# A change to a kernel

A Trainium2 kernel in raw Bass. Each change is traced through the code before it is run; then its result is given, and at the end why.

## The inputs

From the reference program:

~~~python
D_MODEL = 1024
BATCH = 1
SEQ = 1024
DEPTH = 2
N_EVEN = (DEPTH + 1) // 2
N_ODD = DEPTH // 2
NORM_EPS = 1e-5
GLA_HEADS = 4
GLA_DK = 64
GLA_DV = 128
GLA_KEY = GLA_HEADS * GLA_DK
GLA_VAL = GLA_HEADS * GLA_DV
GLA_GATE_RANK = 16
GLA_GATE_NORMALIZER = 16.0
GLA_CHUNK = 64
RWKV_HEADS = 8
RWKV_HEAD = 64
RWKV_W = RWKV_HEADS * RWKV_HEAD
RWKV_DECAY_RANK = 64
RWKV_A_RANK = 64
RWKV_LN_EPS = 64e-5
RWKV_SHIFT = 3 * RWKV_W + RWKV_DECAY_RANK + RWKV_A_RANK
MIX0 = GLA_VAL + RWKV_W
SPLIT0 = [GLA_KEY, 2 * GLA_KEY, 2 * GLA_KEY + GLA_VAL,
          2 * GLA_KEY + GLA_VAL + GLA_GATE_RANK,
          2 * GLA_KEY + GLA_VAL + GLA_GATE_RANK + RWKV_SHIFT]
IN0 = 2 * GLA_KEY + GLA_VAL + GLA_GATE_RANK + RWKV_SHIFT + MIX0
SPLIT_RWKV = [RWKV_W, 2 * RWKV_W, 3 * RWKV_W, 3 * RWKV_W + RWKV_DECAY_RANK]
SWA_Q_HEADS = 16
SWA_KV_HEADS = 4
SWA_GROUP = SWA_Q_HEADS // SWA_KV_HEADS
SWA_HEAD = 64
WINDOW = 128
ROPE_DIMS = SWA_HEAD // 4
ROPE_THETA = 500000.0
def setup_inputs(seed: int = 0) -> dict:
    key = jax.random.key(seed)
    ks = jax.random.split(key, 24)
    f32 = jnp.float32
    nrm = lambda k, s: jax.random.normal(k, s, f32)
    return {
        "x": nrm(ks[0], (BATCH, SEQ, D_MODEL)),
        "norm_w": 1.0 + 0.02 * nrm(ks[1], (DEPTH, D_MODEL)),
        "w_in0": nrm(ks[2], (N_EVEN, D_MODEL, IN0)) * D_MODEL ** -0.5,
        "gla_gk_up": nrm(ks[3], (N_EVEN, GLA_GATE_RANK, GLA_KEY)) * GLA_GATE_RANK ** -0.5,
        "gla_gk_bias": 0.1 * nrm(ks[4], (N_EVEN, GLA_KEY)),
        "gla_norm_w": 1.0 + 0.02 * nrm(ks[5], (N_EVEN, GLA_DV)),
        "rwkv_mu": jax.random.uniform(ks[6], (N_EVEN, RWKV_SHIFT), f32),
        "rwkv_w0": jax.random.uniform(ks[7], (N_EVEN, RWKV_W), f32, -4.0, 1.0),
        "rwkv_w_up": nrm(ks[8], (N_EVEN, RWKV_DECAY_RANK, RWKV_W)) * 0.5 * RWKV_DECAY_RANK ** -0.5,
        "rwkv_a0": 0.2 * nrm(ks[9], (N_EVEN, RWKV_W)),
        "rwkv_a_up": nrm(ks[10], (N_EVEN, RWKV_A_RANK, RWKV_W)) * 0.5 * RWKV_A_RANK ** -0.5,
        "rwkv_k_k": 0.85 + 0.05 * nrm(ks[11], (N_EVEN, RWKV_W)),
        "rwkv_k_a": 1.0 + 0.05 * nrm(ks[12], (N_EVEN, RWKV_W)),
        "rwkv_r_k": 0.1 * nrm(ks[13], (N_EVEN, RWKV_HEADS, RWKV_HEAD)),
        "rwkv_ln_w": 1.0 + 0.02 * nrm(ks[14], (N_EVEN, RWKV_W)),
        "rwkv_ln_b": 0.02 * nrm(ks[15], (N_EVEN, RWKV_W)),
        "w_out0": nrm(ks[16], (N_EVEN, MIX0, D_MODEL)) * MIX0 ** -0.5,
        "w_in1": nrm(ks[17], (N_ODD, D_MODEL, IN1)) * D_MODEL ** -0.5,
        "b_in1": 0.02 * nrm(ks[18], (N_ODD, SWA_QKV)),
        "attn_sinks": 0.5 * nrm(ks[19], (N_ODD, SWA_Q_HEADS)),
        "w_out1": nrm(ks[20], (N_ODD, MIX1, D_MODEL)) * MIX1 ** -0.5,
        "b_out1": 0.02 * nrm(ks[21], (N_ODD, D_MODEL)),
        "final_norm_w": 1.0 + 0.02 * nrm(ks[22], (D_MODEL,)),
    }
def setup_inputs(seed=0):
    import zlib
    import numpy as np
    out = dict(_drawn_inputs(seed))
    spreads = {}
    factors = {'gla_gk_bias': 3.512,
     'gla_norm_w': 101.02,
     'rwkv_w_up': 3.812,
     'rwkv_k_k': 71.96,
     'rwkv_k_a': 2.891,
     'rwkv_ln_w': 128.466,
     'rwkv_ln_b': 118.995,
     'b_in1': 106.64,
     'attn_sinks': 200.0,
     'b_out1': 47.891,
     'final_norm_w': 22.606,
     'rwkv_r_k': 8.0,
     'w_in1': 4.582,
     'w_out1': 4.341}
    for name, (base, spread) in spreads.items():
        noise = np.random.default_rng([zlib.crc32(name.encode()), seed]).standard_normal(out[name].shape)
        drawn = base * np.exp(spread * noise) if base else spread * noise
        out[name] = __import__('jax').numpy.asarray(drawn.astype(out[name].dtype))
    for name, factor in factors.items():
        out[name] = (out[name] * factor).astype(out[name].dtype)
    return out
~~~

## The kernel

This version passes the check below. Parts that the changes do not touch are left out, as marked.

~~~python
import math
from contextlib import ExitStack
import concourse.bass as bass
from concourse import mybir
F = mybir.dt.float32
FR = mybir.dt.float32r
I32 = mybir.dt.int32
ALU = mybir.AluOpType
ACT = mybir.ActivationFunctionType
AX = mybir.AxisListType
ds = bass.ds
P = 128
# ... lines 13 to 18 left out
HB = 512
PAIRS = 4
# ... lines 21 to 44 left out
def trunk(nc, x, w0t, wup, gkup, wout0, w1t, wv1, bv1, wout1, par, bout1, fnorm, ident_d, istack_d, bdones_d,
          maska_d, scan_d, maskd_d, maskb_d, cos_d, sin_d, band_d, out):
    root = ExitStack()
    with root:
# ... lines 49 to 53 left out
        banks = root.enter_context(nc.psum_tensor("ps", [P, 8, HB], F))
        PS = [banks[:, i, :] for i in range(8)]
        par_sb = sb("par", [P, NPAR])
        ident = sb("ident", [P, P])
# ... lines 58 to 67 left out
        rows = {n: sem("rows_" + n) for n in ("done", "added", "normed")}
# ... lines 69 to 71 left out
        def norm_transpose(rows, normed, scratch, high, low, norm_name, load=None, extra_load=None,
# ... lines 73 to 83 left out
            with nc.Block() as block:
                @block.sync
                def _(sp):
                    if rows is not None:
                        for t in range(TT):
                            sp.dma_start(rows[:, t, :], load[:, t, :]).then_inc(row_in[t], 16)
# ... lines 90 to 92 left out
                def _(pool):
# ... lines 94 to 96 left out
                def _(act):
                    act.wait_ge(eps_set, again + 1)
                    for t in range(TT if rows is not None else 0):
# ... lines 100 to 102 left out
                        act.activation(scratch, rows[:, t, :], ACT.Square, accum_out=ms[:, t:t + 1]).then_inc(squared, 1)
# ... lines 104 to 106 left out
                    for g in range(2 * TT):
                        half, k = divmod(g, KT)
                        act.wait_ge(turned, g0 + g + 1)
                        act.activation(high[:, k, half * HB:(half + 1) * HB], PS[g % 4][:], ACT.Copy,
                                       scale=col(norm_name, k)).then_inc(kept_act, 1)
                @block.vector
                def _(dve):
                    dve.memset(eps, EPS).then_inc(eps_set, 1)
                    for t in range(TT if rows is not None else 0):
# ... lines 116 to 118 left out
                        dve.tensor_scalar(normed[:, t, :], rows[:, t, :], rs[:, t:t + 1], None, ALU.mult).then_inc(scaled, 1)
                        if t == 3:
                            dve.wait_ge(const_in, 16 * 3)
                    for g in range(2 * TT):
                        half, k = divmod(g, KT)
                        cols = slice(half * HB, (half + 1) * HB)
# ... lines 125 to 129 left out
                def _(pe):
                    pe.wait_ge(const_in, 16 * 3)
                    for g in range(16):
                        half, k = divmod(g, KT)
                        if g % KT == 0 and rows is not None:
# ... lines 135 to 137 left out
                        for j in range(4):
                            last = pe.transpose(PS[g % 4][:, j * P:(j + 1) * P],
                                                normed[:, 4 * half + j, k * P:(k + 1) * P], ident[:])
# ... lines 141 to 150 left out
        with layer0:
# ... lines 152 to 162 left out
            with half1:
# ... lines 164 to 180 left out
                with nc.Block() as block:
                    @block.sync
                    def _(sp):
                        sp.dma_start(par_sb[:], par).then_inc(const_in, 16)
                        sp.dma_start(ident[:], ident_d).then_inc(const_in, 16)
# ... lines 186 to 195 left out
            with loop:
                chunks0(nc, sb, sem, loop, banks, AR, BK, VT, QK, GV, G, GG, small, ident, istack, maska_d, maskd_d,
# ... lines 198 to 204 left out
            mix_and_out_project(nc, sem, PS, AR, VT, SG, bdones, col, small,
                                x.rearrange("(t p) d -> p t d", p=P), ar_tiles, bk_tiles, H1, VQ, SQ, wo_in, row_in,
                                row_turn(), next_loads, rms, TT, rows, h1_dram, h1_out)
        layer1 = ExitStack()
        with layer1:
# ... lines 210 to 245 left out
            attend(nc, sb, sem, layer1, staged, WH, WL, KH, KL, PS, QT, KTT, V1, SG1, band, band_in, small, col, ident,
# ... lines 247 to 249 left out
            out_project(nc, sem, PS, SG1, WH, WL, WOH, WOL, QT, (BO, FN), (bout1, fnorm), small, SIN[:],
                        out.rearrange("(t p) d -> p t d", p=P), split, rms, 2 * TT, rows, row_in, turn)
def project0(nc, sem, PS, HNH, HNL, WA, WBK, WRAW, WH, WL, parts, wup_sb, xw, gk_sb, gkup, gate_row, gate_dram,
# ... lines 253 to 287 left out
    with nc.Block() as block:
        @block.sync
        def _(sp):
# ... lines 291 to 306 left out
        def _(pool):
# ... lines 308 to 319 left out
        def _(pe):
            def tile(n, par):
# ... lines 322 to 324 left out
                for h in range(2):
                    cols = slice(h * HB, (h + 1) * HB)
# ... lines 327 to 329 left out
            def low_rank(p):
# ... lines 331 to 333 left out
                for j in range(2):
                    for h in range(2):
                        last = pe.matmul(PS[4 + 2 * j + h][:], wup_sb[:, (PAIRS * j + p) * P:(PAIRS * j + p + 1) * P],
                                         xw[:, h * HB:(h + 1) * HB], start=True, stop=True)
# ... lines 338 to 343 left out
            for p in range(PAIRS):
                for j in range(3):
                    if p or j:
                        tile(3 * p + j + 1, (3 * p + j + 1) % 2)
                    if j == 1:
                        pe.wait_ge(kk_sq, p + 1)
                        pe.wait_ge(low_kept, 2 * p + 1)
                        for h in range(2):
                            last = pe.matmul(PS[4 + h][:], bdones[:], sq[:, h * HB:(h + 1) * HB], start=True, stop=True)
# ... lines 353 to 359 left out
            for j in range(GP):
                for h in range(2):
                    last = pe.matmul(PS[4 + 2 * j + h][:], gk_sb[:, j * P:(j + 1) * P], mixd[0:16, h * HB:(h + 1) * HB],
# ... lines 363 to 369 left out
        def _(act):
            def keep(n, dst, func, **kw):
                act.wait_ge(tile_done, n + 1)
                for h in range(2):
                    ins = act.activation(dst[:, h * HB:(h + 1) * HB], tile_bank[n % 2][h][:], func, **kw)
                ins.then_inc(tile_kept, 1)
            def keep_raw(n):
                if n >= 2:
                    act.wait_ge(mixed, n - 1)
                keep(n, RAW[:, n % 2, 1:T + 1], ACT.Copy)
# ... lines 380 to 383 left out
            for p in range(PAIRS):
# ... lines 385 to 388 left out
                for j, bias in enumerate(("w0", "a0")):
                    act.wait_ge(low_done, 2 * p + j + 1)
                    for h in range(2):
                        ins = act.activation((sw, sa)[j][:, h * HB:(h + 1) * HB], PS[4 + 2 * j + h][:], ACT.Sigmoid,
# ... lines 393 to 405 left out
                for h in range(2):
                    ins = act.activation(nrm[:, h * HB:(h + 1) * HB], PS[4 + h][:], ACT.Sqrt)
# ... lines 408 to 412 left out
            for h in range(2):
                ins = act.activation(mixd[0:16, h * HB:(h + 1) * HB], tile_bank[W0_GLOW % 2][h][0:16, :], ACT.Copy)
# ... lines 415 to 417 left out
            for j in range(GP):
                z = (nrm, cum)[j]
                act.wait_ge(gz_done, j + 1)
                for h in range(2):
                    ins = act.activation(z[:, h * HB:(h + 1) * HB], PS[4 + 2 * j + h][:], ACT.Identity, bias=col("gk_bias", j))
                ins.then_inc(gz_kept, 1)
            for j in range(GP):
                l = (e2, sw)[j]
                keep(W0_GLA + j, QK[:, 0, j, :], ACT.Copy, scale=GLA_SCALE)
# ... lines 427 to 436 left out
            for j in range(2, 4):
                keep(W0_GLA + j, QK[:, 1, j % 2, :], ACT.Copy)
            act.wait_ge(g_scaled, 4)
            for j in range(4):
                keep(W0_GLA + 4 + j, GV[:, j, :], ACT.Copy)
            for j in range(KT):
                if j:
                    act.wait_ge(gate_out, 16 * j)
                keep(W0_GATE + j, gate_row, ACT.Silu)
# ... lines 446 to 448 left out
        def _(dve):
# ... lines 450 to 518 left out
def chunks0(nc, sb, sem, ctx, banks, AR, BK, VT, QK, GV, G, GG, small, ident, istack, maska_d, maskd_d, maskb_d,
# ... lines 520 to 523 left out
    HEADS = 2 * PAIRS
    JOIN = LEVELS - 2
    B = C // 2
    QTR = [(e, b, slice(e * C + b * B, e * C + (b + 1) * B)) for e in range(2) for b in range(2)]
    def half(i):
        return slice(i * C, (i + 1) * C)
    def flat(b):
        return b[:].rearrange("p h t -> p (h t)")
# ... lines 532 to 541 left out
    near = buf("near", [P, LEVELS, B], I32)
    first = buf("first", [P, C], I32)
    eye = buf("eye", [P, B])
    BA = [buf(f"BA{i}", [P, 2, PAIRS, 2, C]) for i in range(2)]
    AK = [buf(f"AK{i}", [P, 2, PAIRS, 2, C]) for i in range(2)]
    TM = [shared(HEADS, B) for _ in range(JOIN + 1)]
    X, T21 = shared(HEADS, B), shared(HEADS, B)
    XT0 = shared(HEADS, C)
    XT = [buf(f"XTL{i}", [P, HEADS, C]) for i in range(2)]
    VS, KS, BT = ([buf(f"{n}{i}", [P, PAIRS, 2, C]) for i in range(2)] for n in ("VS", "KS", "BT"))
    AKV, RR, U = (buf(n, [P, HEADS, C]) for n in ("AKV", "RR", "U"))
    S = [buf(f"S{i}", [P, PAIRS, C]) for i in range(4)]
    SD = buf("SD", [P, PAIRS, C])
    KP, BP = shared(PAIRS, P), shared(PAIRS, P)
    OC, SQ = buf("OC", [P, HEADS, C]), buf("CSQ", [P, HEADS, C])
# ... lines 557 to 565 left out
    bank = [banks[:, i, :] for i in range(8)]
    PAIR, STATE = banks[:, 0:2, :], banks[:, 2:4, :]
    names = ("gate_in masks_in masks_set zeroed presets spare_zero "
             "b_prod a_prod k_prod t_prod x_prod xt_prod x12_prod as_prod u_prod m_prod akv_prod rs_prod o_prod "
             "gls_prod qs_prod go_prod turned "
             "ba_kept x0_kept ga_kept ak_kept tm_kept x_kept xt_kept t21_kept x12_kept rr_kept u_kept s_kept akv_kept "
# ... lines 572 to 584 left out
    def tokens(d, e=None, b=None):
        at = d * P + (0 if e is None else e * C) + (0 if b is None else b * B)
        return slice(at, at + (P if e is None else C if b is None else B))
    with nc.Block() as block:
        @block.sync
        def _(sp):
# ... lines 591 to 595 left out
            for h in range(2):
                n, cols = (h + 1) * ND // 2, slice(h * HB, (h + 1) * HB)
# ... lines 598 to 609 left out
        def _(pool):
# ... lines 611 to 637 left out
            def bonus(d):
                after(pool, "rs_prod", d + 1)
                r = AR[:, 1, :, tokens(d)]
                pool.tensor_tensor(r, r, BK[:, 1, :, tokens(d)], ALU.mult).then_inc(s["rk"], 1)
            pool.wait_ge(gate_out, 16 * KT)
            pool.memset(S[0][:], 0.0)
            pool.memset(GS[0][:], 0.0)
            for b in GA:
                ins = pool.memset(b[:], 0.0)
            ins.then_inc(s["zeroed"], 1)
            pool.wait_ge(s["zeroed"], 1)
            for p in range(ND + 2):
                n, o = p, p - 1
                if 0 <= o < ND:
                    decay_state(2 * o)
                if 0 <= o - 1:
                    square_output(o - 1)
                if n < ND:
                    scale_keys(KP, BK[:, 1], G, n, "k", "k_scaled")
                if 0 <= o - 1:
                    scale_output(o - 1)
                if n < ND:
                    scale_keys(BP, BK[:, 0], G, n, "b", "b_scaled")
                if 0 <= o < ND:
                    decay_state(2 * o + 1)
                    square_gla(o)
                if n < ND:
                    scale_keys(GKP, QK[:, 1], GG, n, "gk", "gk_scaled")
                if 0 <= o < ND:
                    bonus(o)
        @block.tensor
        def _(pe):
            turns = [0]
            def heads():
                return ((a, q, a * PAIRS + q) for q in range(PAIRS) for a in range(2))
            def turn(count, src):
                after(pe, "turn_kept", turns[0])
                turns[0] += 1
                for q in range(count):
                    last = pe.transpose(bank[7][:, q * P:(q + 1) * P], src(q), ident[:])
                last.then_inc(s["turned"], 1)
            def cross(d, left, done):
                for q in range(PAIRS):
                    for e in range(2):
                        for a in range(2):
                            last = pe.matmul(bank[a][half(e), q * P:(q + 1) * P], left[half(a), q, tokens(d, e)],
                                             AR[half(a), :, q, tokens(d, e)], start=True, stop=True)
                last.then_inc(s[done], 1)
            def near_and_gla(d):
                after(pe, "ba_kept", d + 1)
                after(pe, "x0_kept", d + 1)
                for q in range(PAIRS):
                    for e, b, rows in QTR:
                        for a in range(2):
                            pe.matmul(bank[a][rows, q * B:(q + 1) * B], AR[half(a), 0, q, tokens(d, e, b)],
                                      BK[half(a), 0, q, tokens(d, e, b)], start=True, stop=True)
                for j in range(GP):
                    for e in range(2):
                        for a in range(2):
                            last = pe.matmul(bank[a][half(e), P + j * C:P + (j + 1) * C], QK[half(a), 1, j, tokens(d, e)],
                                             QK[half(a), 0, j, tokens(d, e)], start=True, stop=True)
                last.then_inc(s["a_prod"], 1)
            def join(d, l):
                x = TM[0] if l == 1 else X
                if l == 1:
                    after(pe, "ga_kept", d + 1)
                else:
                    after(pe, "x_kept", JOIN * d + l - 1)
                for a, q, h in heads():
                    for e, b, rows in QTR:
                        last = pe.matmul(bank[4][rows, h * B:(h + 1) * B], BA[d % 2][rows, a, q, 0, b * B:(b + 1) * B],
                                         x[rows, h, :], start=True, stop=True)
                last.then_inc(s["t_prod"], 1)
            def extend(d, l):
                xt = XT0 if l == 1 else XT[d % 2]
                after(pe, "tm_kept", JOIN * d + l)
                if l == 1:
                    after(pe, "x12_kept", d)
                    after(pe, "spare_zero", 1)
                else:
                    after(pe, "xt_kept", JOIN * d + l - 1)
                for a, q, h in heads():
                    for e, b, rows in QTR:
                        last = pe.matmul(bank[5][rows, h * B:(h + 1) * B], xt[rows, h, b * B:(b + 1) * B],
                                         TM[l][rows, h, :], start=True, stop=True)
                last.then_inc(s["x_prod"], 1)
                for a, q, h in heads():
                    for e, b, rows in QTR:
                        last = pe.matmul(bank[6][rows, h * C + b * B:h * C + (b + 1) * B], TM[l][rows, h, :],
                                         xt[rows, h, b * B:(b + 1) * B], start=True, stop=True)
                last.then_inc(s["xt_prod"], 1)
            def join_halves(d):
                after(pe, "x_kept", JOIN * (d + 1))
                for a, q, h in heads():
                    for e in range(2):
                        upper, lower = QTR[2 * e][2], QTR[2 * e + 1][2]
                        last = pe.matmul(bank[4][lower, h * B:(h + 1) * B], BA[d % 2][upper, a, q, 0, B:C],
                                         X[upper, h, :], start=True, stop=True)
                last.then_inc(s["t_prod"], 1)
            def extend_halves(d):
                after(pe, "t21_kept", d + 1)
                after(pe, "xt_kept", JOIN * (d + 1))
                for a, q, h in heads():
                    for e in range(2):
                        upper, lower = QTR[2 * e][2], QTR[2 * e + 1][2]
                        last = pe.matmul(bank[6][upper, h * C + B:(h + 1) * C], T21[lower, h, :],
                                         XT[d % 2][lower, h, B:C], start=True, stop=True)
                last.then_inc(s["x12_prod"], 1)
            def read_state(d, e):
                c = 2 * d + e
                after(pe, "s_kept", c)
                if e == 0:
                    after(pe, "akv_kept", d + 1)
                for q in range(PAIRS):
                    for a in range(2):
                        last = pe.matmul(bank[2 + a][half(e), q * C:(q + 1) * C], AR[half(a), 0, q, tokens(d, e)],
                                         S[c % 4][half(a), q, :], start=True, stop=True)
                last.then_inc(s["as_prod"], 1)
            def solve(d, e):
                c = 2 * d + e
                after(pe, "x12_kept", d + 1)
                for a, q, h in heads():
                    last = pe.matmul(bank[2][half(e), h * C:(h + 1) * C], XT[d % 2][half(e), h, :], RR[half(e), h, :],
                                     start=True, stop=True)
                last.then_inc(s["u_prod"], 1)
            def add_keys(d, e):
                after(pe, "rr_kept", 2 * d + e + 1)
                for a, q, h in heads():
                    pe.matmul(bank[3][half(a), q * C:(q + 1) * C], KS[d % 2][half(e), q, a, :], VS[d % 2][half(e), q, a, :],
                              start=(q == 0), stop=False, skip_group_check=True)
            def add_solved(d, e):
                c = 2 * d + e
                after(pe, "u_kept", c + 1)
                for a, q, h in heads():
                    last = pe.matmul(bank[3][half(a), q * C:(q + 1) * C], BT[d % 2][half(e), q, a, :], U[half(e), h, :],
                                     start=False, stop=True, skip_group_check=True)
                last.then_inc(s["m_prod"], 1)
            def state_output(d):
                after(pe, "ak_kept", min(d + 2, ND))
                for q in range(PAIRS):
                    for e in range(2):
                        for a in range(2):
                            last = pe.matmul(bank[a][half(e), q * C:(q + 1) * C], AR[half(a), 1, q, tokens(d, e)],
                                             S[(2 * d + e) % 4][half(a), q, :], start=(q == 0), stop=False,
                                             skip_group_check=True)
                last.then_inc(s["rs_prod"], 1)
            def near_output(d):
                after(pe, "rs_prod", d + 1)
                for a, q, h in heads():
                    for left, right in ((AK[d % 2][:, a, q, 1, :], VS[d % 2][:, q, a, :]),
                                        (BA[d % 2][:, a, q, 1, :], U[:, h, :])):
                        for e in range(2):
                            last = pe.matmul(bank[a][half(e), q * C:(q + 1) * C], left[half(e)], right[half(e)],
                                             start=False, stop=True, skip_group_check=True)
                last.then_inc(s["o_prod"], 1)
            def key_values(d):
                after(pe, "ak_kept", d + 1)
                for a, q, h in heads():
                    for e in range(2):
                        last = pe.matmul(bank[2][half(e), h * C:(h + 1) * C], AK[d % 2][half(e), a, q, 0, :],
                                         VS[d % 2][half(e), q, a, :], start=True, stop=True)
                last.then_inc(s["akv_prod"], 1)
            def gla_state(d):
                after(pe, "ga_kept", min(d + 2, ND))
                after(pe, "o_centred", d)
                after(pe, "turn_kept", turn_no["gk", d])
                for j in range(GP):
                    for e in range(2):
                        for a in range(2):
                            last = pe.matmul(bank[e][half(a), j * P:(j + 1) * P], GKT[half(e), j, half(a)],
                                             GVT[half(e), 2 * j + a, :], start=True, stop=True)
                last.then_inc(s["gls_prod"], 1)
            def gla_state_output(d):
                after(pe, "gs_kept", 2 * d + 2)
                for j in range(GP):
                    for e in range(2):
                        for a in range(2):
                            last = pe.matmul(bank[a][half(e), j * P:(j + 1) * P], QK[half(a), 0, j, tokens(d, e)],
                                             GS[(2 * d + e) % 3][half(a), j, :], start=(j == 0), stop=False,
                                             skip_group_check=True)
                last.then_inc(s["qs_prod"], 1)
            def gla_near_output(d):
                after(pe, "qs_prod", d + 1)
                for j in range(GP):
                    for a in range(2):
                        for e in range(2):
# ... lines 824 to 829 stand in the diff
                n, o = p, p - 1
# ... lines 831 to 857 stand in the diff
                    read_state(o, 1)
# ... lines 859 to 869 stand in the diff
                        after(pe, "ga_kept", 1)
                    cross(n, BK[:, 1], "k_prod")
# ... lines 872 to 877 stand in the diff
                    extend(n, 4)
# ... lines 879 to 902 stand in the diff
        @block.vector
        def _(dve):
            def keep_cross(dst, d, prod, done):
                after(dve, prod, d + 1)
                dve.tensor_tensor(dst[d % 2][:].rearrange("p a q k t -> p a q (k t)"),
                                  PAIR.rearrange("p a (q k) -> p a q k", q=PAIRS),
                                  maska[:].rearrange("p k t -> p (k t)").unsqueeze(1).unsqueeze(1)
                                  .to_broadcast([P, 2, PAIRS, P]), ALU.mult).then_inc(s[done], 1)
            def keep_first_turned(d):
                dve.copy_predicated(XT0[:].rearrange("p (a q) t -> p a q t", a=2),
                                    first[:].unsqueeze(1).unsqueeze(1).to_broadcast([P, 2, PAIRS, C]),
                                    PAIR.rearrange("p a (q k t) -> p a q k t", q=PAIRS, k=2)[:, :, :, 0, :]
                                    ).then_inc(s["x0_kept"], 1)
            def keep_products(d):
                after(dve, "a_prod", d + 1)
                dve.copy_predicated(TM[0][:].rearrange("p (a q) t -> p a q t", a=2),
                                    near[:, 0].unsqueeze(1).unsqueeze(1).to_broadcast([P, 2, PAIRS, B]),
                                    PAIR[:, :, 0:P].rearrange("p a (q t) -> p a q t", q=PAIRS))
                dve.copy_predicated(GA[d % 2][:], maska[:, 1].unsqueeze(1).unsqueeze(1).to_broadcast([P, 2, GP, C]).bitcast(I32),
                                    PAIR[:, :, P:2 * P].rearrange("p a (j t) -> p a j t", j=GP)).then_inc(s["ga_kept"], 1)
            def keep_join(d, l):
                after(dve, "t_prod", (JOIN + 1) * d + l)
                dve.copy_predicated(TM[l][:], near[:, l].unsqueeze(1).to_broadcast([P, HEADS, B]),
                                    bank[4][:, 0:HEADS * B].rearrange("p (h t) -> p h t", h=HEADS)).then_inc(s["tm_kept"], 1)
            def right_side(d, e):
                c = 2 * d + e
                after(dve, "as_prod", c + 1)
                after(dve, "akv_kept", d + 1)
                dve.tensor_tensor(RR[half(e)].rearrange("p (a q) v -> p a (q v)", a=2), STATE[half(e), :, 0:PAIRS * C],
                                  AKV[half(e)].rearrange("p (a q) v -> p a (q v)", a=2), ALU.add).then_inc(s["rr_kept"], 1)
            def new_state(d, e):
                c = 2 * d + e
                after(dve, "m_prod", c + 1)
                after(dve, "s_decayed", c + 1)
                dve.tensor_tensor(S[(c + 1) % 4][:].rearrange("p q v -> p (q v)"), SD[:].rearrange("p q v -> p (q v)"),
                                  bank[3][:, 0:PAIRS * C], ALU.add).then_inc(s["s_kept"], 1)
            def new_gla_state(d):
                after(dve, "gls_prod", d + 1)
                for e in range(2):
                    c = 2 * d + e
                    if e:
                        dve.wait_ge(s["gs_kept"], 2 * d + 1)
                    for j in range(GP):
                        ins = dve.scalar_tensor_tensor(out=GS[(c + 1) % 3][:, j, :], in0=GS[c % 3][:, j, :],
                                                       scalar=GG[:, j, c:c + 1], in1=bank[e][:, j * P:(j + 1) * P],
                                                       op0=ALU.mult, op1=ALU.add)
                    ins.then_inc(s["gs_kept"], 1)
            def centre(d):
                after(dve, "o_prod", d + 1)
                after(dve, "o_scaled", d)
                o = PAIR[:, :, 0:PAIRS * C]
                dve.tensor_reduce(osum, o.rearrange("p a (q v) -> p a q v", q=PAIRS), AX.X, ALU.add
                                  ).then_inc(s["o_summed"], 1)
                dve.wait_ge(s["o_summed"], d + 1)
                dve.scalar_tensor_tensor(out=OC[:].rearrange("p (a q) v -> p a q v", a=2),
                                         in0=osum.rearrange("p (a q) -> p a q", a=2).unsqueeze(3).to_broadcast([P, 2, PAIRS, C]),
                                         scalar=-1.0 / C, in1=o.rearrange("p a (q v) -> p a q v", q=PAIRS),
                                         op0=ALU.mult, op1=ALU.add).then_inc(s["o_centred"], 1)
            def variance(d):
                after(dve, "o_squared", d + 1)
                dve.tensor_reduce(ovar, OQ[:], AX.X, ALU.add).then_inc(s["o_reduced"], 1)
            def invert_output(d):
                after(dve, "o_rooted", d + 1)
                dve.reciprocal(ovar, ovar).then_inc(s["o_inverted"], 1)
            def gla_norm_of(d):
                after(dve, "g_squared", d + 1)
                dve.tensor_reduce(gss, GQ, AX.X, ALU.add).then_inc(s["g_reduced"], 1)
            def scale_gla(d):
                after(dve, "g_rooted", d + 1)
                dve.reciprocal(gss, gss).then_inc(s["g_inverted"], 1)
                dve.wait_ge(s["g_inverted"], d + 1)
                dve.tensor_tensor(GO[:], GO[:], gss.unsqueeze(2).to_broadcast([P, 2 * GP, P]), ALU.mult
                                  ).then_inc(s["g_scaled"], 1)
            def gate_gla(d):
                dve.wait_ge(s["turned"], turn_no["go", d])
                if d == 0:
                    dve.wait_ge(s["gate_in"], 16)
                sg = SG[:, 0:4, tokens(d)]
                dve.scalar_tensor_tensor(out=sg, in0=bank[7][:].rearrange("p (h t) -> p h t", h=2 * GP), scalar=gla_norm,
                                         in1=sg, op0=ALU.mult, op1=ALU.mult).then_inc(s["turn_kept"], 1)
            dve.wait_ge(gate_out, 16 * KT)
            dve.memset(leps, LN_EPS)
            dve.memset(geps, EPS)
            dve.memset(bank[6][:], 0.0).then_inc(s["spare_zero"], 1)
            dve.wait_ge(s["masks_in"], 48)
            dve.tensor_tensor(near[:], maskd[:, :, 0:B], maskd[:, :, B:C], ALU.bitwise_or)
            dve.tensor_tensor(first[:], maskb[:, 0, 0, :], maskb[:, 0, 1, :], ALU.bitwise_or)
            dve.tensor_tensor(eye[:], istack[:, 0:B], istack[:, B:C], ALU.add).then_inc(s["masks_set"], 1)
            dve.wait_ge(s["masks_set"], 1)
            dve.wait_ge(s["presets"], 1)
            dve.wait_ge(s["zeroed"], 1)
            keep_cross(BA, 0, "b_prod", "ba_kept")
            keep_first_turned(0)
            keep_products(0)
            for p in range(ND + 2):
                n, o = p, p - 1
                ahead, back = n < ND, 0 <= o < ND
                if 0 <= o - 1:
                    variance(o - 1)
                if ahead:
                    keep_join(n, 1)
                if back:
                    right_side(o, 0)
                    new_gla_state(o)
                if 0 <= o - 1:
                    invert_output(o - 1)
                if ahead:
                    keep_join(n, 2)
                if back:
                    new_state(o, 0)
                if ahead:
                    keep_join(n, 3)
                if back:
                    right_side(o, 1)
                if ahead:
                    keep_cross(AK, n, "k_prod", "ak_kept")
                if back:
                    gla_norm_of(o)
                if ahead:
                    keep_join(n, 4)
                if back:
                    new_state(o, 1)
                    scale_gla(o)
                    centre(o)
                if n + 1 < ND:
                    keep_cross(BA, n + 1, "b_prod", "ba_kept")
                    keep_first_turned(n + 1)
                if back:
                    gate_gla(o)
                if n + 1 < ND:
                    keep_products(n + 1)
        @block.scalar
        def _(act):
            def keep(dst, src, done):
                act.activation(dst, src, ACT.Copy).then_inc(s[done], 1)
            def keep_turn(dst, name, d):
                act.wait_ge(s["turned"], turn_no[name, d])
                n = GP if name == "gk" else PAIRS
                keep(dst, bank[7][:, 0:n * P], "turn_kept")
            def keep_x(d, l):
                after(act, "x_prod", JOIN * d + l)
                keep(flat(X), bank[5][:, 0:HEADS * B], "x_kept")
                after(act, "xt_prod", JOIN * d + l)
                keep(flat(XT[d % 2]), bank[6][:], "xt_kept")
            def keep_t21(d):
                after(act, "t_prod", (JOIN + 1) * (d + 1))
                keep(flat(T21), bank[4][:, 0:HEADS * B], "t21_kept")
            def keep_x12(d):
                after(act, "x12_prod", d + 1)
                keep(XT[d % 2][:, :, B:C], bank[6][:].rearrange("p (h t) -> p h t", h=HEADS)[:, :, B:C], "x12_kept")
            def keep_solved(d, e):
                after(act, "u_prod", 2 * d + e + 1)
                keep(U[half(e)].rearrange("p h v -> p (h v)"), bank[2][half(e), :], "u_kept")
            def keep_key_values(d):
                after(act, "akv_prod", d + 1)
                keep(flat(AKV), bank[2][:], "akv_kept")
            def keep_gla(d):
                after(act, "go_prod", d + 1)
                keep(GO[:].rearrange("p (j a) v -> p a j v", a=2), PAIR[:, :, 0:GP * P].rearrange("p a (j v) -> p a j v", j=GP), "go_kept")
            def root_gla(d):
                after(act, "g_reduced", d + 1)
                act.activation(gss, gss, ACT.Sqrt, scale=1.0 / P, bias=geps).then_inc(s["g_rooted"], 1)
            def root_output(d):
                after(act, "o_reduced", d + 1)
                act.activation(ovar, ovar, ACT.Sqrt, scale=1.0 / C, bias=leps).then_inc(s["o_rooted"], 1)
            act.wait_ge(gate_out, 16 * KT)
            act.wait_ge(s["masks_set"], 1)
            for b in TM:
                act.activation(b[:], eye[:].unsqueeze(1).to_broadcast([P, HEADS, B]), ACT.Copy)
            act.activation(XT0[:], istack[:].unsqueeze(1).to_broadcast([P, HEADS, C]), ACT.Copy).then_inc(s["presets"], 1)
            for p in range(ND + 2):
                n, o = p, p - 1
                ahead, back = n < ND, 0 <= o < ND
                if 0 <= o - 1:
                    root_output(o - 1)
                if ahead:
                    keep_x(n, 1)
                if back:
                    keep_solved(o, 0)
                if ahead:
                    keep_turn(VS[n % 2][:].rearrange("p q a v -> p (q a v)"), "v", n)
                    keep_x(n, 2)
                    keep_turn(KS[n % 2][:].rearrange("p q a v -> p (q a v)"), "k", n)
                if back:
                    keep_gla(o)
                if 0 <= o - 1:
                    keep_turn(AR[:, 0, :, tokens(o - 1)], "o", o - 1)
                if ahead:
                    keep_x(n, 3)
                if back:
                    keep_solved(o, 1)
                if ahead:
                    keep_turn(BT[n % 2][:].rearrange("p q a v -> p (q a v)"), "b", n)
                    keep_x(n, 4)
                if back:
                    root_gla(o)
                if ahead:
                    keep_turn(GVT[:].rearrange("p h v -> p (h v)"), "gv", n)
                    keep_t21(n)
                    keep_key_values(n)
                    keep_x12(n)
                    keep_turn(GKT[:].rearrange("p j v -> p (j v)"), "gk", n)
def mix_and_out_project(nc, sem, PS, AR, VT, SG, bdones, col, small, x_dram, XR, W, H1, normed_rows, scratch,
                        w_in, row_in, turn, next_loads, rms, r, rows, h1_dram, h1_out):
    names = ("rk summed affine bonus chain gated")
    s = {n: sem("m_" + n) for n in names.split()}
    s.update(rms)
    s.update(rows)
    AHEAD = 3
    ms, sd, rs, eps = small[:, 0:8], small[:, 8:16], small[:, 16:24], small[:, 24:25]
    with nc.Block() as block:
        @block.sync
        def _(sp):
            sp.wait_ge(s["gated"], 2 * PAIRS)
            for t in range(TT):
                sp.dma_start(XR[:, t, :], x_dram[:, t, :]).then_inc(row_in[t], 16)
            next_loads(sp)
            for t in range(TT):
                sp.wait_ge(s["added"], t + 1)
                sp.dma_start(h1_dram[:, t, :], H1[:, t, :]).then_inc(h1_out, 16)
        @block.tensor
        def _(pe):
            def products(t, ks):
                for h in range(2):
                    for k in ks:
                        last = pe.matmul(PS[2 * (t % 4) + h][:], SG[:, k, t * P:(t + 1) * P], W[:, k, h * HB:(h + 1) * HB],
                                         start=(k == 0), stop=(k == KT - 1))
                return last
            def sums(i):
# ... lines 1132 to 1135 left out
                pe.matmul(PS[6 + i % 2][:], bdones[:], AR[:, 1, p, h * HB:(h + 1) * HB], start=True, stop=True
# ... lines 1137 to 1155 left out
        def _(act):
            for h in range(2):
                for p in range(PAIRS):
                    rk, o = (AR[:, i, p, h * HB:(h + 1) * HB] for i in (1, 0))
# ... lines 1160 to 1169 left out
        def _(dve):
# ... lines 1171 to 1175 left out
            for i in range(2 * PAIRS):
                h, p = divmod(i, PAIRS)
                cols = slice(h * HB, (h + 1) * HB)
# ... lines 1179 to 1192 left out
            for t in range(TT):
                dve.wait_ge(row_in[t], 16 * turn)
                dve.wait_ge(s["done"], t + 1)
                for h in range(2):
                    ins = dve.tensor_tensor(H1[:, t, h * HB:(h + 1) * HB], PS[2 * (t % 4) + h][:],
                                            XR[:, t, h * HB:(h + 1) * HB], ALU.add)
# ... lines 1199 to 1214 left out
def out_project(nc, sem, PS, A, AH, AL, WH, WL, R, tables, tables_dram, small, scratch, out, split, rms, r, rows,
# ... lines 1216 to 1220 left out
    s.update(rows)
    ms, sd, eps = (small[:, i:j] for i, j in ((0, 8), (8, 16), (24, 25)))
    with nc.Block() as block:
        @block.sync
        def _(sp):
# ... lines 1226 to 1232 left out
        def _(pe):
            pe.wait_ge(split, 2 * KT)
            for t in range(TT):
# ... lines 1236 to 1238 left out
                for h in range(2):
                    cols = slice(h * HB, (h + 1) * HB)
# ... lines 1241 to 1244 left out
        def _(pool):
# ... lines 1246 to 1250 left out
        def _(act):
# ... lines 1252 to 1265 left out
        def _(dve):
# ... lines 1267 to 1278 left out
            for t in range(TT):
                dve.wait_ge(s["biased"], t + 1)
                dve.wait_ge(s["done"], TT + t + 1)
                for h in range(2):
                    cols = slice(h * HB, (h + 1) * HB)
# ... lines 1284 to 1290 left out
def project_values(nc, sem, PS, HNH, HNL, WVH, WVL, BV, KTT, V1, band, band_d, band_in, rope_in, extra_pool):
    v_done, v_kept = sem("p1_v_done"), sem("p1_v_kept")
    with nc.Block() as block:
        @block.sync
        def _(sp):
            sp.dma_start(band, band_d).then_inc(band_in, 16)
        @block.gpsimd
        def _(pool):
            extra_pool(pool)
        @block.tensor
        def _(pe):
# ... lines 1302 to 1308 left out
        def _(dve):
# ... lines 1310 to 1315 left out
def project1(nc, sem, PS, HNH, HNL, W1, WH, WL, COS, SIN, SW, QT, KTT, SG1, small, w1t, col, w_in, w_turns, parts,
# ... lines 1317 to 1323 left out
    with nc.Block() as block:
        @block.sync
        def _(sp):
# ... lines 1327 to 1332 left out
        def _(pe):
            def tile(n, par, turn):
# ... lines 1335 to 1337 left out
                for h in range(2):
                    cols = slice(h * HB, (h + 1) * HB)
# ... lines 1340 to 1348 left out
        def _(pool):
# ... lines 1350 to 1361 left out
        def _(act):
            def keep(n, dst, func, **kw):
                act.wait_ge(tile_done, n + 1)
                for h in range(2):
                    ins = act.activation(dst[:, h * HB:(h + 1) * HB], PS[2 * (n % 2) + h][:], func, **kw)
                ins.then_inc(tile_kept, 1)
            act.wait_ge(bq, 1)
            for j in range(Q_TILES):
                keep(W1_Q + j, QT[:, j, :], ACT.Identity, scale=GLA_SCALE, bias=bqs[:, j:j + 1])
            for j in range(2):
                keep(W1_K + j, KTT[:, j, P:], ACT.Identity, bias=col("b_k", j))
            for j in range(KT):
                keep(W1_GATE + j, SG1[:, j, :], ACT.Silu)
        @block.vector
        def _(dve):
# ... lines 1377 to 1397 left out
def attend(nc, sb, sem, ctx, staged, QH, QL, KH, KL, PS, QT, KTT, V1, SG1, band, band_in, small, col, ident, free,
# ... lines 1399 to 1411 left out
    with nc.Block() as block:
        def after(eng, name, n, plain=False):
# ... lines 1414 to 1427 left out
        def _(sp):
# ... lines 1429 to 1440 left out
        def _(pool):
# ... lines 1442 to 1455 left out
        def _(pe):
            def scores(g, j, u):
                after(pe, "scored", g - 1)
                for a in range(2):
                    rows = slice(a * C, (a + 1) * C)
                    last = products3(pe, PS[2 * (j % 2) + a][:, 0:2 * P],
                                     lambda k: (QH[rows, u, j, :], KH[rows, u, j // 4, :]),
                                     lambda k: (QL[rows, u, j, :], KL[rows, u, j // 4, :]), 1)
                last.then_inc(s["s_prod"], 1)
            def turn_probs(t, j):
                after(pe, "exped", t + 1)
                after(pe, "pt_kept", t - 1)
                for a in range(2):
                    for b in range(2):
                        last = pe.transpose(PS[4 + j % 2][:, (2 * a + b) * P:(2 * a + b + 1) * P],
                                            PR[:, j % 2, a, b * P:(b + 1) * P], ident[:])
# ... lines 1472 to 1484 left out
            def turn_output(half, b):
                after(pe, "o_kept", half + 1)
                for j in range(HT):
                    last = pe.transpose(PS[6 + b][:, j * P:(j + 1) * P], OS[:, HT * b + j, :], ident[:])
# ... lines 1489 to 1505 left out
        def _(act):
# ... lines 1507 to 1524 left out
        def _(dve):
# ... lines 1526 to 1580 left out
def _layout(inputs):
# ... lines 1582 to 1626 left out
    ident = np.eye(P, dtype=np.float32)
# ... lines 1628 to 1653 left out
    return {
# ... lines 1655 to 1658 left out
        "ident_d": ident, "istack_d": istack, "bdones_d": bdones, "maska_d": maska, "scan_d": scanm, "maskd_d": maskd,
# ... lines 1660 to 1673 left out
~~~

## The check

Each version is built for the chip and then run in the instruction-level simulator with its race detector on. The run must end, and the outputs must be finite and agree with the reference within bounds. A version can fail by a data race, a semaphore race, a deadlock, NaN or inf, wrong values, a read of memory that it has not written, or a refusal by the build. The simulator fills memory that was never written with NaN and refuses most reads of bytes that still belong to an earlier tile.

## Change 1, to the kernel above

~~~diff
--- before.py
+++ after.py
@@ -824,6 +824,9 @@
                             last = pe.matmul(bank[a][half(e), j * P:(j + 1) * P], GA[d % 2][half(e), a, j, :],
                                              GVT[half(e), 2 * j + a, :], start=False, stop=True, skip_group_check=True)
                 last.then_inc(s["go_prod"], 1)
+            def keep_going(n=3):
+                for _ in range(n):
+                    pe.matmul(bank[5][:, HB // 2:HB // 2 + P], ident[:], ident[:], start=True, stop=True)
             cross(0, BK[:, 0], "b_prod")
             near_and_gla(0)
             for p in range(ND + 2):
@@ -831,27 +834,32 @@
                 ahead, back = n < ND, 0 <= o < ND
                 if back:
                     read_state(o, 0)
+                keep_going()
                 if ahead:
                     join(n, 1)
                 if back:
                     gla_state(o)
+                keep_going()
                 if ahead:
                     extend(n, 1)
                 if back:
                     add_keys(o, 0)
                     solve(o, 0)
+                keep_going()
                 if ahead:
                     turn(PAIRS, lambda q: VT[:, q, tokens(n)])
                     join(n, 2)
                 if back:
                     add_solved(o, 0)
                     gla_state_output(o)
+                keep_going()
                 if ahead:
                     extend(n, 2)
                     after(pe, "k_scaled", n + 1)
                     turn(PAIRS, lambda q: KP[:, q, :])
                 if back:
                     gla_near_output(o)
+                keep_going()
                 if ahead:
                     join(n, 3)
                 if back:
@@ -859,11 +867,13 @@
                 if 0 <= o - 1:
                     after(pe, "o_scaled", o)
                     turn(PAIRS, lambda q: OB[:, q].rearrange("p a v -> p (a v)"))
+                keep_going()
                 if ahead:
                     extend(n, 3)
                 if back:
                     add_keys(o, 1)
                     solve(o, 1)
+                keep_going()
                 if ahead:
                     after(pe, "go_kept", n)
                     if n == 0:
@@ -872,6 +882,7 @@
                     join(n, 4)
                 if back:
                     add_solved(o, 1)
+                keep_going()
                 if ahead:
                     after(pe, "b_scaled", n + 1)
                     turn(PAIRS, lambda q: BP[:, q, :])
@@ -879,24 +890,30 @@
                 if back:
                     after(pe, "go_kept", o + 1)
                     state_output(o)
+                keep_going()
                 if ahead:
                     turn(2 * GP, lambda q: GV[:, q, tokens(n)])
                 if back:
                     near_output(o)
+                keep_going()
                 if ahead:
                     join_halves(n)
                     key_values(n)
+                keep_going()
                 if n + 1 < ND:
                     after(pe, "ak_kept", n + 1)
                     after(pe, "o_centred", o + 1)
                     cross(n + 1, BK[:, 0], "b_prod")
+                keep_going()
                 if ahead:
                     extend_halves(n)
                 if back:
                     after(pe, "g_scaled", o + 1)
                     turn(2 * GP, lambda q: GO[:, q, :])
+                keep_going()
                 if n + 1 < ND:
                     near_and_gla(n + 1)
+                keep_going()
                 if ahead:
                     after(pe, "gk_scaled", n + 1)
                     turn(GP, lambda q: GKP[:, q, :])
~~~

### Trace

1. The diff, hunk by hunk.
- Hunk 1 adds `keep_going(n=3)`: three `pe.matmul` into `bank[5][:, HB // 2:HB // 2 + P]`, which is columns 256..383 on all 128 partitions. Both operands are `ident[:]`, with `start=True, stop=True`, no wait and no increment.
- Hunk 2 adds five calls: after `read_state(o, 0)`, after `gla_state`, after `solve(o, 0)`, after `gla_state_output`, and after `gla_near_output`.
- Hunk 3 adds calls after the "o" turn and after `solve(o, 1)`.
- Hunk 4 adds a call after `add_solved(o, 1)`.
- Hunk 5 adds calls after `state_output`, `near_output`, `key_values`, the next `cross`, the "go" turn and `near_and_gla(n + 1)`.
- No semaphore, tile or existing wait changes.

2. Operand legality. `ident` is `sb("ident", [P, P])`, fp32 in SBUF, so K = 128, M = 128 and N = 128. The output is 128 fp32 columns, 512 bytes per partition at byte offset 1024 of a 2048-byte bank, ending at 1536. It stays in one bank, and TensorE writes PSUM. Stationary and moving operands may be the same tensor, as both are reads. Legal.

3. Is `ident` loaded? `sp.dma_start(ident[:], ident_d).then_inc(const_in, 16)` is in an earlier block, and `norm_transpose` has `pe.wait_ge(const_in, 16 * 3)` on the tensor queue before its first transpose. The existing `turn` reads the same `ident[:]`. The bytes are written before the first added read.

4. Are columns 256..383 of bank 5 live data? HEADS = 2 * PAIRS = 8 and B = 32 (C = 64, from `half(i)` covering two halves of 128). `extend` writes `bank[5][rows, h * B:(h + 1) * B]`, so h = 7 ends at column 256. `keep_x` reads `bank[5][:, 0:HEADS * B]`, columns 0..255. No bytes overlap, so the data in use is not overwritten.

5. Can `start=True` clear bits that an open group needs? It clears the written bits of all of bank 5 across all four quadrants. Every other matmul in bank 5 in this block is also `start=True, stop=True`, so no partial sum is open there. The groups that do stay open across calls (`add_keys` then `add_solved`, `state_output` then `near_output`, `gla_state_output` then `gla_near_output`) live in banks 3, 0 and 1. A call between them leaves their bits alone. Values are therefore not changed by the flags.

6. Semaphores. No increment is added, so every `t_prod`, `x_prod`, `xt_prod` and `turned` count is as before. No wait is added either, so no cycle can form. `turns[0]` is untouched.

7. Does another engine use bank 5 while an added matmul runs? The reader is on ScalarE: `keep_x` waits with `after(act, "x_prod", JOIN * d + l)`, then runs `keep(flat(X), bank[5][:, 0:HEADS * B], "x_kept")`. It reads all 128 partitions, so all four quadrants of bank 5. The Trainium skill's PSUM page states that two engines must be kept apart per bank and quadrant, that a TensorE write beside a ScalarE read raises `PSUM_COLLISION` even on disjoint columns, and that the reader can get wrong data. Disjoint columns from step 4 thus do not settle it.

8. Trip p = 0 by hand (n = 0, o = -1, so `ahead` true and `back` false).
- `read_state` is skipped. `keep_going` writes bank 5; nobody has read it yet in this block, so no conflict.
- `join(0, 1)` writes bank 4 and increments `t_prod` to 1. `keep_going` writes bank 5 again; `x_prod` is 0, so ACT is still held.
- `extend(0, 1)` waits for `tm_kept` 1, writes bank 5, and increments `x_prod` to 1. It then issues 32 small matmuls into bank 6 and increments `xt_prod` to 1.
- `if back:` is false, so the next instructions on PE are the three matmuls into bank 5. Nothing between them and `x_prod` = 1 waits for `x_kept`.
- ACT, released at `x_prod` = 1, reads bank 5 at any moment from there until it increments `x_kept` to 1.
The first PE wait naming `x_kept` is in `join(0, 2)`: `after(pe, "x_kept", JOIN * d + l - 1)` = 1. It comes after this call and after `turn(PAIRS, ...)`.

9. Could the 32 matmuls into bank 6 give an order? They only take time. PE issues them without waiting on ACT, and ACT may start late, so no semaphore edge runs from the end of the bank 5 read to the added write. PE queue order binds PE alone.

10. A middle trip, p = 3 (n = 3, o = 2). After `extend(3, 1)`, `x_prod` = 13. Then `add_keys(2, 0)` waits for `rr_kept` 5, and `solve(2, 0)` waits for `x12_kept` 3. `rr_kept` comes from DVE's `right_side`, which depends on `as_prod` and `akv_kept` of the earlier pair. `x12_kept` 3 precedes `keep_x(3, 1)` on ACT. Neither implies `x_kept` = 13, so the call after `solve(o, 0)` is unordered with that read as well.

11. Other places. After `extend(n, 2)` at p = 0, the "k" turn waits for `turn_kept` 1. ACT does `keep_turn(VS, "v")` before `keep_x(n, 2)`, so that count does not cover the second read, and the following call is open. After `extend(0, 3)` the next call follows directly. After `extend(n, 4)` comes the call behind `state_output`, while `x_kept` 4(n+1) is awaited only in `join_halves`. The calls after `key_values` and later are behind that wait, so they are closed for trip n.

12. Last trips. At p = ND, `ahead` is false and all bank 5 reads ended before `join_halves(ND - 1)` let PE on. The calls at p = ND and ND + 1 meet no reader in this block. These close.

13. Was the earlier code free of this pattern? Each writer of bank 5 had its previous reader awaited: `extend(d, l)` follows `join(d, l)`, which waits for `x_kept` 4d + l - 1, and `extend(d + 1, 1)` follows `join_halves(d)`, which waits for 4(d + 1). PE never wrote bank 5 during an ACT read. The change breaks exactly this property.

14. Weighing. No deadlock, lost count, illegal operand or overwritten live byte was found. The fault met first is at p = 0: the call right after `extend(0, 1)` writes bank 5 with no order against ACT's read in `keep_x(0, 1)`. The forecast is a report of a PSUM bank conflict between TensorE and ScalarE. The remaining doubt is whether the detector treats disjoint columns of a bank as a conflict.

Verdict before the run: it fails with a data race (chance of passing: 17 in 100).

### Result

The version failed with a data race.

~~~text
PsumBankConflict: PSUM bank conflict (core 0): PE WRITE(ps) and the earlier Activation READ(ps) both use PSUM bank 5, partitions 0-31, and nothing orders them: the earlier instruction is Activation instruction #167 and engine PE is only synchronized with Activation instructions through #166.
Prior Instruction I-8744 : ACT Activation wait:S[c_x_prod]>=1 out=[dt.float32@SG_set+6144:[[8192, 128], [1, 256]]] in=[dt.float32@ps_set+2560:[[4096, 128], [1, 256]], 0, 1, 0] func=ActivationFunctionType.Copy  update:S[c_x_kept]++1
Current Instruction I-2326 :  PE Matmult out=[dt.float32@ps_set+2816:[[4096, 128], [1, 128]]] in=[dt.float32@ident_set:[[128, 128], [1, 128]], dt.float32@ident_set:[[128, 128], [1, 128]]] start_tensor_calc=True stop_tensor_calc=True tile_size=(128, 128) tile_position=(0, 0) 
~~~

## Trying a fix

Step 8 found this fault: PE's write at `ps_set+2816` is the `keep_going` call behind `extend(0, 1)`, and ACT I-8744 is `keep_x(0, 1)`. PE must wait for `x_kept` to match every `x_prod` posted, also at the calls steps 10 and 11 left open.

~~~diff
--- before.py
+++ after.py
@@ -669,4 +669,5 @@
         def _(pe):
             turns = [0]
+            grown = [0]
             def heads():
                 return ((a, q, a * PAIRS + q) for q in range(PAIRS) for a in range(2))
@@ -722,4 +723,5 @@
                                          TM[l][rows, h, :], start=True, stop=True)
                 last.then_inc(s["x_prod"], 1)
+                grown[0] += 1
                 for a, q, h in heads():
                     for e, b, rows in QTR:
@@ -826,4 +828,5 @@
                 last.then_inc(s["go_prod"], 1)
             def keep_going(n=3):
+                after(pe, "x_kept", grown[0])
                 for _ in range(n):
                     pe.matmul(bank[5][:, HB // 2:HB // 2 + P], ident[:], ident[:], start=True, stop=True)
~~~

`grown` counts `extend` calls as the kernel is built, so each filler follows the last ACT read of bank 5. The new risk is a deadlock from waiting earlier. Before each `keep_x`, ACT needs only turns, `u_prod` and `go_prod` that PE has already issued, and `root_output` needs no later PE work. No increment is added. What remains is the left-out body of `after`, likely a plain guarded wait, and left-out Pool lines. Chance of passing: 90 in 100.

The patched version passed the check.

The pass confirms that waiting for the posted count orders the fillers behind the reads, and that no deadlock followed; the patched version was not run on a chip. It cures the fault and gives up the overlap of fillers with ScalarE's bank 5 reads. "ACT needs only turns, `u_prod` and `go_prod`" is too narrow. `keep_x` itself waits for `x_prod` and `xt_prod`, and before the next trip's first `keep_x` ACT also waits for `g_reduced`, `t_prod`, `akv_prod` and `x12_prod`. The PE work behind these waits is issued before the filler that waits for that `keep_x`, so no deadlock follows. The body of `after` is among the lines left out, so that it makes a wait is read from its name and its use.

## Why change 1 failed

The deciding rule is in the Trainium skill's PSUM page: two engines must be kept apart per PSUM bank and quadrant, even on disjoint columns. Before the change, PE's only writes to bank 5 in this block were in `extend`, each after the first behind a wait for the previous `x_kept`.

A chip can be harmed: that page measured `PSUM_COLLISION` and wrong reads on overlap in time. Whether this pair overlaps there is not run.

The trace in hindsight. The trace's forecast was right. Step 8 decided it, with step 7's bank and quadrant rule; the call after `solve(o, 0)` at p = 0 is the message's pair.

Step 13 is false as worded for l = 1: "`extend(d, l)` follows `join(d, l)`, which waits for `x_kept` 4d + l - 1". `join(d, 1)` waits for `ga_kept` d + 1; the wait for 4d is in `join_halves(d - 1)`, which its next clause names. Its conclusion stands.

Step 14's doubt about disjoint columns is settled by the message. The further open calls of steps 10 and 11 were not reached as failures in the failing version; in the patched version the wait inside `keep_going` covers them too, with counts 4n + 1 to 4n + 4 behind the four `extend` calls of a trip.

To carry over. When filler matmuls without waits are added to a PSUM bank's unused columns, check every other engine's read or write of that bank, in the quadrants that the filler writes, for semaphore edges that order it before or after each filler, since disjoint columns of one bank and quadrant still conflict.
